# A change to a kernel

A Trainium2 kernel in Tile. Each change is traced through the code before it is run; then its result is given, and at the end why.

## The inputs

From the reference program:

~~~python
D_MODEL = 1024
BATCH = 1
SEQ = 256
DEPTH = 1
D_MIX = D_MODEL
NSA_HEADS = 8
NSA_KV_GROUPS = 2
NSA_HEAD_DIM = 64
NSA_HPG = NSA_HEADS // NSA_KV_GROUPS
CMP_BLOCK = 32
CMP_STRIDE = 16
CMP_HIDDEN = 256
SLC_BLOCK = 64
SLC_TOPK = 8
WINDOW = 512
FORCE_SCORE = 1e4
GLA_HEADS = 4
GLA_DK = 64
GLA_DV = 128
GLA_GATE_RANK = 16
GLA_TAU = 16.0
GLA_CHUNK = 64
ROPE_THETA = 500000.0
ROT_DIM = NSA_HEAD_DIM // 4
D_FF = 2816
CONV_W = 3
EPS = 1e-6
Q_BLOCK = 64
NEG = -1e30
NSA_Q_W = NSA_HEADS * NSA_HEAD_DIM
NSA_KV_W = NSA_KV_GROUPS * NSA_HEAD_DIM
GLA_QK_W = GLA_HEADS * GLA_DK
GLA_V_W = GLA_HEADS * GLA_DV
IN_SPLITS = [NSA_Q_W, 6 * NSA_KV_W, 3 * NSA_HEADS, GLA_QK_W, GLA_QK_W, GLA_V_W, GLA_GATE_RANK, GLA_V_W]
D_IN = sum(IN_SPLITS)
GRID_W = 64
D_CONV = 1024
CONV_WIDTH = 3
N_HEADS = 8
N_KV_HEADS = 2
HEAD_DIM = 128
AXIS_DIM = HEAD_DIM // 2
ROPE_THETA_2 = 10000.0
Q_BLOCK_2 = 128
D_Q = N_HEADS * HEAD_DIM
D_KV = N_KV_HEADS * HEAD_DIM
N_GROUPS = 8
EXPERTS_PER_GROUP = 8
def setup_inputs(seed=0):
    out = dict(first_inputs(seed))
    for name, value in second_inputs(seed + 1).items():
        if name != "x":
            out[name + "_2"] = value
    return out
def setup_inputs(seed=0):
    import zlib
    import numpy as np
    out = dict(_drawn_inputs(seed))
    spreads = {}
    factors = {'nsa_q_norm': 3.837,
     'nsa_k_norm': 4.188,
     'cmp_pos_k': 5.382,
     'norm1_g_2': 2.675,
     'q_norm_g_2': 8.0,
     'k_norm_g_2': 8.0,
     'norm2_g_2': 3.097}
    for name, (base, spread) in spreads.items():
        noise = np.random.default_rng([zlib.crc32(name.encode()), seed]).standard_normal(out[name].shape)
        drawn = base * np.exp(spread * noise) if base else spread * noise
        out[name] = __import__('jax').numpy.asarray(drawn.astype(out[name].dtype))
    for name, factor in factors.items():
        out[name] = (out[name] * factor).astype(out[name].dtype)
    return out
~~~

## The kernel

This version passes the check below. Parts that the changes do not touch are left out, as marked.

~~~python
from contextlib import ExitStack
import numpy as np
import concourse.bass as bass
import concourse.tile as tile
from concourse import mybir
from concourse._compat import with_exitstack
F32 = mybir.dt.float32
F32R = mybir.dt.float32r
BF = mybir.dt.bfloat16
I32 = mybir.dt.int32
AF = mybir.ActivationFunctionType
OP = mybir.AluOpType
AX = mybir.AxisListType
S, D = 256, 1024
EPS = 1e-6
NEG = -1e30
DFF = 2816
NE, DE = 64, 512
SLOTS = 32
RSQRT_MAGIC = float(0x5F3759DF)
def _consts():
    f = np.float32
# ... lines 23 to 33 left out
    def rope(t):
        a = (t.astype(f)[..., None] * inv).astype(f)
        cs, sn = np.cos(a).astype(f), np.sin(a).astype(f)
        return np.concatenate([cs, cs], -1), np.concatenate([-sn, sn], -1)
# ... lines 38 to 55 left out
CST, CLAY = _consts()
# ... lines 57 to 61 left out
PCOLS = _o
# ... lines 63 to 66 left out
RCOLS = _o
def _pack(inp):
    col = lambda a: np.asarray(a).reshape(-1, 128).T
    pe = lambda a: np.asarray(a)[0].reshape(16, 2, 64).transpose(1, 2, 0).reshape(128, 16)
    cw = np.asarray(inp["conv_w"])[0].reshape(3, 44, 128).transpose(2, 1, 0).reshape(128, 132)
    cw2 = np.asarray(inp["conv_w_2"])[0].reshape(3, 8, 128).transpose(2, 1, 0).reshape(128, 24)
    par = np.concatenate([col(inp["attn_norm"]), col(inp["ffn_norm"]), col(inp["norm1_g_2"]), col(inp["norm2_g_2"]),
                          cw, col(inp["conv_b"]), cw2, pe(inp["cmp_pos_k"]), pe(inp["cmp_pos_v"])], 1)
    r = lambda a: np.asarray(a).reshape(-1)
    row = np.concatenate([r(inp["nsa_q_norm"]), r(inp["nsa_k_norm"]), r(inp["gla_out_norm"]), r(inp["q_norm_g_2"]),
                          r(inp["k_norm_g_2"]), r(inp["norm2_g_2"])])[None]
    wg2 = np.concatenate([np.asarray(inp["gla_w_gate2"])[0], np.asarray(inp["gla_b_gate"])], 0)
    return np.ascontiguousarray(par), np.ascontiguousarray(row), np.ascontiguousarray(wg2)
@with_exitstack
def block_kernel(ctx: ExitStack, tc: tile.TileContext, A, out, dbg=None, stop=None):
    nc = tc.nc
    dbg = dbg or {}
    consts = ctx.enter_context(tc.tile_pool(name="consts", bufs=1))
    res = ctx.enter_context(tc.tile_pool(name="res", bufs=1))
    NR = 4
    ring = ctx.enter_context(tc.tile_pool(name="ring", bufs=NR))
    def dump(name, t):
        if name in dbg:
            nc.sync.dma_start(dbg[name], t)
    def load_raw(w, c0, n, name, k0=0, nk=8):
        t = ring.tile([128, nk, n], F32, name=name, tag="w")
        nc.sync.dma_start(t, w[k0 * 128:(k0 + nk) * 128, c0:c0 + n].rearrange("(k p) n -> p k n", p=128))
        return t
    dense = ExitStack()
    hla = dense.enter_context(tc.tile_pool(name="hla", bufs=4))
    xpool = dense.enter_context(tc.tile_pool(name="xpool", bufs=1))
    hlp = [[(hla, 4)], 0]
    def split(src, name, pool=None):
        sh = list(src.shape)
        if pool is None:
# ... lines 102 to 107 left out
            hi = pool.tile(sh, F32R, name=name + "h", tag="hi")
            lo = pool.tile(sh, F32R, name=name + "l", tag="lo")
        else:
            hi = pool.tile(sh, F32R, name=name + "h")
            lo = pool.tile(sh, F32R, name=name + "l")
        nc.scalar.activation(hi, src, AF.Copy)
        nc.vector.tensor_sub(lo, src, hi.bitcast(F32))
        return hi, lo
    def load_k(w, c0, n, name, k0=0, nk=8):
        out_, per = [], 1024 // n
        for k in range(k0, k0 + nk, 2 * per):
            raw = load_raw(w, c0, n, name, k, 2 * per)
            out_ += [(k + j * per, split(raw[:, j * per:(j + 1) * per], name)) for j in range(2)]
        return out_
    def load_c(w, c0, n, name):
        out_ = []
        for c in range(c0, c0 + n, 256):
            raw = load_raw(w, c, 256, name)
            out_ += [split(raw[:, :, j * 128:(j + 1) * 128], name) for j in range(2)]
        return out_
    xres = res.tile([128, 2, D], F32, name="xres")
    h1 = res.tile([128, 2, D], F32, name="h1")
    ident = consts.tile([128, 128], F32, name="ident")
    nc.scalar.dma_start(ident, A["ident"])
    par = consts.tile([128, PCOLS], F32, name="par")
# ... lines 133 to 135 left out
    cst = consts.tile([128, CST.shape[1]], F32, name="cst")
    def cc(k):
        o, n = CLAY[k]
        return cst[:, o:o + n]
    def pp(k):
        o, n = PLAY[k]
        return par[:, o:o + n]
    def rr(k):
        o, n = RLAY[k]
        return row[:, o:o + n]
    identb = consts.tile([128, 128], BF, name="identb")
    negb = consts.tile([128, 128], BF, name="negb")
    cmpb = consts.tile([128, 2, 16], BF, name="cmpb")
    beforeb = consts.tile([128, 128], BF, name="beforeb")
    onesb = consts.tile([128, 128], BF, name="onesb")
    def rsqrt_mean(ss, n, width, name):
        p = ss.shape[0]
        v = small.tile([p, n], F32, name=name + "v")
        nc.vector.tensor_scalar(v, ss, 1.0 / width, EPS, op0=OP.mult, op1=OP.add)
        y = small.tile([p, n], F32, name=name + "y")
        t = small.tile([p, n], F32, name=name + "t")
# ... lines 157 to 162 left out
        return y
    def copy(i, o, a, scale=None):
        if i % 2:
            nc.scalar.activation(o, a, AF.Copy, scale=1.0 if scale is None else scale)
        elif scale is None:
            nc.vector.tensor_copy(o, a)
        else:
            nc.vector.tensor_scalar(o, a, scale, None, op0=OP.mult)
    def gained_T(src, gain, pt_of, xp=None, half=None):
        hi, lo = xp or (xpool.tile([128, 8, S], F32R, name="xh"), xpool.tile([128, 8, S], F32R, name="xl"))
        for k2 in range(4) if half is None else (2 * half, 2 * half + 1):
            pt = pt_of()
            for k in range(2):
# ... lines 176 to 178 left out
            for k in range(2):
                kt = 2 * k2 + k
                p = pt[:, k * 256:k * 256 + 256]
                nc.scalar.activation(hi[:, kt], p, AF.Copy, scale=gain[:, kt:kt + 1])
                nc.vector.scalar_tensor_tensor(lo[:, kt], p, gain[:, kt:kt + 1], hi[:, kt].bitcast(F32),
                                               op0=OP.mult, op1=OP.subtract)
        return hi, lo
    def rstd_of(src, junk, name):
        sh = small.tile([128, 2, 2], F32, name=name + "sh")
        ss = small.tile([128, 2], F32, name=name + "ss")
        for h in range(2):
            for t in range(2):
                s = slice(h * 512, (h + 1) * 512)
                nc.scalar.activation(junk[:, s], src[:, t, s], AF.Square, accum_out=sh[:, h, t:t + 1])
        nc.vector.tensor_add(ss, sh[:, 0], sh[:, 1])
        return rsqrt_mean(ss, 2, D, name)
    def row_of(col, pool, pt_of, name):
        p = pt_of()
        for t in range(2):
            nc.tensor.matmul(p[:, t * 128:(t + 1) * 128], col[:, t:t + 1].to_broadcast([128, 128]), ident, start=True, stop=True)
        r = pool.tile([128, S], F32, name=name)
        nc.vector.tensor_copy(r, p[:, :S])
        return r
    def tokmm(o, xp, t, pieces, first=True, last=True):
        for j, (k0, wp) in enumerate(pieces):
            nk = wp[0].shape[1]
            n = 0
            for a, b in ((0, 0), (1, 0), (0, 1)):
                for k in range(nk):
                    nc.tensor.matmul(o, xp[a][:, k0 + k, t * 128:(t + 1) * 128], wp[b][:, k], start=(first and j == 0 and n == 0),
                                     stop=(last and j == len(pieces) - 1 and n == 3 * nk - 1))
                    n += 1
    def featmm(o, wp, xp, nk=8):
        n = 0
        for a, b in ((0, 0), (1, 0), (0, 1)):
            for k in range(nk):
                nc.tensor.matmul(o, wp[b][:, k], xp[a][:, k], start=(n == 0), stop=(n == 3 * nk - 1))
                n += 1
    TILE = dict(reuse_waits="tile")
    HL1 = 2
    w_in = A["w_in"]
    m1 = ExitStack()
    late = m1.enter_context(tc.tile_pool(name="late", bufs=1))
    small = m1.enter_context(tc.tile_pool(name="small1", bufs=2))
    mix = m1.enter_context(tc.tile_pool(name="mix", bufs=1))
    hlb = m1.enter_context(tc.tile_pool(name="hl1", bufs=HL1))
    hlp[0] = [(hla, 4), (hlb, HL1)]
    psum = m1.enter_context(tc.tile_pool(name="psum1", bufs=1, space=bass.MemoryType.PSUM))
    def pf(name="pf"):
        return psum.tile([128, 512], F32, name=name, tag="f", bufs=3)
    def pc_(name="pc"):
        return psum.tile([128, 512], F32, name=name, tag="c", bufs=2)
    def pt_(name="pt"):
        return psum.tile([128, 512], F32, name=name, tag="t", bufs=2)
    def po_(name="po"):
        return psum.tile([128, 512], F32, name=name, tag="o", bufs=1)
    xp = gained_T(xres, pp("attn_norm"), pf)
    cT = mix.tile([128, 2, S], F32, name="cT", tag="eT", bufs=2)
    pcv = pf()
    for i in range(2):
        raw = ring.tile([128, 8, 128], F32, name="w_cmp", tag="w")
        nc.sync.dma_start(raw, w_in[:, 512 + 128 * i:640 + 128 * i].rearrange("(k p) n -> p k n", p=128))
        featmm(pcv[:, i * 256:(i + 1) * 256], split(raw, "w_cmp"), xp)
    rstd = rstd_of(xres, h1[:, 1], "n1")
    row = mix.tile([128, 640], F32, name="row")
    nc.scalar.dma_start(row, A["row"][:, :640].to_broadcast([128, 640]))
    w_gg = mix.tile([128, 8, 48], F32, name="w_gg")
    nc.gpsimd.memset(w_gg, 0.0)
    nc.scalar.dma_start(w_gg[:, :, 0:24], w_in[:, 1280:1304].rearrange("(k p) n -> p k n", p=128))
    nc.scalar.dma_start(w_gg[:, :, 32:48], w_in[:, 2328:2344].rearrange("(k p) n -> p k n", p=128))
    wg2 = mix.tile([17, 256], F32, name="wg2")
    nc.scalar.dma_start(wg2, A["wg2"])
    w2c = mix.tile([128, 2, 2, 64], F32, name="w2c")
    nc.scalar.dma_start(w2c[:, 0], A["cmp_w2_k"].rearrange("(k p) n -> p k n", p=128))
    nc.scalar.dma_start(w2c[:, 1], A["cmp_w2_v"].rearrange("(k p) n -> p k n", p=128))
    qg = late.tile([128, 2, 8, 64], F32, name="qg", tag="qg_og")
    qsq = h1[:, 0].rearrange("p (t h d) -> p t h d", t=2, h=8)
    kg = mix.tile([128, 2, 4, 64], F32, name="kg", tag="kg_kdk")
    ksqq = mix.tile([128, 2, 4, 64], F32, name="ksqq", tag="ksqq_la")
    vv = mix.tile([128, 2, 4, 64], F32, name="vv")
    gt = mix.tile([128, 2, 8, 3], F32, name="gt")
    pqs = [pf(), pf()]
    wq = load_k(w_in, 0, 512, "w_q")
    nc.sync.dma_start(cst, A["cst"])
    nc.gpsimd.tensor_copy(identb, ident)
    nc.gpsimd.tensor_copy(negb, cc("negm"))
    nc.gpsimd.tensor_copy(cmpb, cc("cmpm").rearrange("p (t n) -> p t n", t=2))
    nc.gpsimd.tensor_copy(beforeb, cc("before"))
    nc.gpsimd.memset(onesb, 1.0)
    for pc in wq:
        for t in range(2):
            tokmm(pqs[t], xp, t, [pc], first=(pc[0] == 0), last=(pc[0] == 6))
    rrow = row_of(rstd, mix, pc_, "rrow1")
    rr2 = rrow[:, None, :].to_broadcast([128, 2, S])
    nc.vector.tensor_mul(cT, pcv.rearrange("p (i t) -> p i t", i=2), rr2)
    for t in range(2):
        pq = pqs[t]
        pq8 = pq.rearrange("p (h d) -> p h d", h=8)
        nc.scalar.activation(qsq[:, t], pq8, AF.Square, scale=rstd[:, t:t + 1])
        nc.vector.scalar_tensor_tensor(qg[:, t], pq8, rstd[:, t:t + 1], rr("qg")[:, None, :].to_broadcast([128, 8, 64]),
                                       op0=OP.mult, op1=OP.mult)
    pks = [pf(), pf()]
    for pc in load_k(w_in, 768, 512, "w_kv"):
        for t in range(2):
            tokmm(pks[t], xp, t, [pc], first=(pc[0] == 0), last=(pc[0] == 6))
    ggp = split(w_gg, "w_gg", pool=mix)
    for t in range(2):
        pk = pks[t]
        pk4 = pk.rearrange("p (b c g d) -> p b c g d", b=2, c=2, g=2)
        nc.scalar.activation(ksqq[:, t].rearrange("p (b g) d -> p b g d", b=2), pk4[:, :, 0], AF.Square, scale=rstd[:, t:t + 1])
        for b in range(2):
            nc.vector.scalar_tensor_tensor(kg[:, t, 2 * b:2 * b + 2], pk4[:, b, 0], rstd[:, t:t + 1],
                                           rr("kg")[:, 64 + 64 * b:128 + 64 * b][:, None, :].to_broadcast([128, 2, 64]),
                                           op0=OP.mult, op1=OP.mult)
        nc.scalar.activation(vv[:, t].rearrange("p (b g) d -> p b g d", b=2), pk4[:, :, 1], AF.Copy, scale=rstd[:, t:t + 1])
    pg = pc_()
    featmm(pg[:48, :S], ggp, xp)
    gl = mix.tile([17, S], F32, name="gl")
    nc.gpsimd.memset(gl, 1.0)
    nc.vector.tensor_mul(gl[:16], pg[32:48, :S], rrow[32:48])
    gr = mix.tile([128, S], F32, name="gr", tag="gr_pcT")
# ... lines 300 to 303 left out
        nc.tensor.transpose(pt[:, t * 128:(t + 1) * 128], gr[:, t * 128:(t + 1) * 128], ident)
    nc.scalar.activation(gt.rearrange("p t h c -> p t (h c)"), pt[:, :256].rearrange("p (t c) -> p t c", t=2)[:, :, :24],
                         AF.Tanh, scale=0.5)
    nc.vector.tensor_scalar(gt, gt, 0.5, 0.5, op0=OP.mult, op1=OP.add)
    nc.vector.tensor_mul(gt[:, :, :, 0], gt[:, :, :, 0], cc("cmpok")[:, :, None].to_broadcast([128, 2, 8]))
    qt = mix.tile([128, 2, S], F32, name="qt")
    kt_ = mix.tile([128, 2, S], F32, name="kt_")
    for i, dst in enumerate((qt, kt_)):
        pq = pf()
        for f, wp in enumerate(load_c(w_in, 1304 + 256 * i, 256, "w_gqk")):
            featmm(pq[:, f * 256:(f + 1) * 256], wp, xp)
        copy(i, dst.rearrange("p f t -> p (f t)"), pq)
    def rope1(x, nh, name):
        a = small.tile([128, 2, nh, 16], F32, name=name + "a", bufs=1)
        b = small.tile([128, 2, nh, 16], F32, name=name + "b", bufs=1)
        co = cc("ropec").rearrange("p (t d) -> p t d", t=2)
        si = cc("ropes").rearrange("p (t d) -> p t d", t=2)
        nc.vector.tensor_mul(a, x[:, :, :, 0:16], co[:, :, None, :].to_broadcast([128, 2, nh, 16]))
        nc.vector.tensor_mul(b[:, :, :, 0:8], x[:, :, :, 8:16], si[:, :, None, 0:8].to_broadcast([128, 2, nh, 8]))
        nc.vector.tensor_mul(b[:, :, :, 8:16], x[:, :, :, 0:8], si[:, :, None, 8:16].to_broadcast([128, 2, nh, 8]))
        nc.vector.tensor_add(x[:, :, :, 0:16], a, b)
    qss = small.tile([128, 16], F32, name="qss")
    nc.vector.tensor_reduce(qss, qsq.rearrange("p t h d -> p (t h) d"), axis=AX.X, op=OP.add)
    qrs = rsqrt_mean(qss, 16, 64, "qr")
    kss = small.tile([128, 8], F32, name="kss2")
    nc.vector.tensor_reduce(kss, ksqq.rearrange("p t h d -> p (t h) d"), axis=AX.X, op=OP.add)
    krs = rsqrt_mean(kss, 8, 64, "kr")
    qg3 = qg.rearrange("p t h d -> p (t h) d")
    nc.vector.tensor_mul(qg3, qg3, qrs[:, :, None].to_broadcast([128, 16, 64]))
    kg3 = kg.rearrange("p t h d -> p (t h) d")
    nc.vector.tensor_mul(kg3, kg3, krs[:, :, None].to_broadcast([128, 8, 64]))
    rope1(qg, 8, "rq")
    rope1(kg, 4, "rk")
    kd = h1[:, 1].rearrange("p (t h u d) -> p t h u d", t=2, h=4, u=2)
    for t in range(2):
        nc.scalar.activation(kd[:, t], kg[:, t][:, :, None, :].to_broadcast([128, 4, 2, 64]), AF.Copy)
    qT = mix.tile([128, 4, S], F32, name="qT")
    kT = mix.tile([128, 4, S], F32, name="kT")
    for t in range(2):
        pt = pt_()
        for p in range(4):
            nc.tensor.transpose(pt[:, p * 128:(p + 1) * 128], qg[:, t, 2 * p:2 * p + 2].rearrange("p a d -> p (a d)"), ident)
        nc.scalar.activation(qT[:, :, t * 128:(t + 1) * 128], pt.rearrange("p (a t) -> p a t", a=4), AF.Copy, scale=0.125)
        pt = pt_()
        for p in range(4):
            nc.tensor.transpose(pt[:, p * 128:(p + 1) * 128], kd[:, t, p].rearrange("p a d -> p (a d)"), ident)
        nc.vector.tensor_copy(kT[:, :, t * 128:(t + 1) * 128], pt.rearrange("p (a t) -> p a t", a=4))
    dump("qT", qT)
    dump("kT", kT)
    sel = mix.tile([128, 2, 2, 64], F32, name="sel")
# ... lines 354 to 357 left out
    tb = mix.tile([128, 2, 16, 2, 16], F32, name="tb", tag="tb_amq")
    nc.gpsimd.memset(tb, 0.0)
    for i, pe in enumerate((pp("pe_k"), pp("pe_v"))):
# ... lines 361 to 363 left out
        cd = late.tile([128, 2, 16, 16], F32, name="cd", tag="cd", bufs=2)
        nc.scalar.activation(cd.rearrange("p g a b -> p (g a b)"), pd, AF.Copy)
        for g in range(2):
            for h in range(2):
# ... lines 368 to 381 left out
    hid = mix.tile([128, 128], F32, name="hid")
# ... lines 383 to 385 left out
    hidT = mix.tile([128, 2, 2, 2, 16], F32, name="hidT")
    nc.vector.tensor_copy(hidT.rearrange("p a b c d -> p (a b c d)"), pt[:, :128])
    hv = mix.tile([128, 2, 2, 4, 16], F32, name="hv")
# ... lines 389 to 396 left out
    vc = mix.tile([128, 8, 64], F32, name="vc")
    vr = small.tile([128, 64], F32, name="vr", bufs=1)
    nc.scalar.activation(vr, pv[:, 0:64], AF.Copy)
    nc.gpsimd.tensor_mul(vc, vr[:, None, :].to_broadcast([128, 8, 64]),
                         cc("hmask")[:, :, None].to_broadcast([128, 8, 64]))
    kc = small.tile([32, 64], F32, name="kc", bufs=1)
    ksq = small.tile([32, 64], F32, name="ksq", bufs=1)
    kss = small.tile([32, 1], F32, name="kss")
# ... lines 405 to 407 left out
    ra = small.tile([32, 16], F32, name="kra")
    rb = small.tile([32, 2, 8], F32, name="krb")
# ... lines 410 to 413 left out
    kcd = small.tile([128, 2, 64], F32, name="kcd", bufs=1)
# ... lines 415 to 418 left out
    kcT = mix.tile([128, 2, 2, 16], F32, name="kcT")
    kct = small.tile([128, 2, 16], F32, name="kct")
# ... lines 421 to 423 left out
    mixh = late.tile([128, 8, S], F32R, name="mixh")
    mixl = late.tile([128, 8, S], F32R, name="mixl")
    def put_mix(k0, n, cols, p):
        nc.scalar.activation(mixh[:, k0:k0 + n, cols], p, AF.Copy)
        nc.vector.tensor_sub(mixl[:, k0:k0 + n, cols], p, mixh[:, k0:k0 + n, cols].bitcast(F32))
    la = mix.tile([128, 2, 256], F32, name="la", tag="ksqq_la")
    py = pf()
    for t in range(2):
        nc.tensor.matmul(py[:, t * 256:(t + 1) * 256], gl[:, t * 128:(t + 1) * 128], wg2, start=True, stop=True)
    e = mix.tile([128, 512], F32, name="gle", tag="eT", bufs=2)
    nc.scalar.activation(e, py, AF.Abs)
    nc.scalar.activation(e, e, AF.Exp, scale=-1.0)
    nc.scalar.activation(e, e, AF.Ln, bias=1.0)
    nc.vector.scalar_tensor_tensor(la.rearrange("p t f -> p (t f)"), py, 0.0, e, op0=OP.min, op1=OP.subtract)
    bT = mix.tile([128, 2, S], F32, name="bT")
    pb_ = pf()
    for f in range(2):
        for t in range(2):
            nc.tensor.matmul(pb_[:, f * 256 + t * 128:f * 256 + (t + 1) * 128], la[:, t, f * 128:(f + 1) * 128], cc("tri"),
                             start=True, stop=True)
    nc.vector.tensor_copy(bT.rearrange("p f t -> p (f t)"), pb_)
    b4 = bT.rearrange("p f (c i) -> p (f c) i", i=64)
    def decays(name, kind):
        e = mix.tile([128, 2, S], F32, name=name, tag="eT", bufs=2)
        src, sc_ = bT, (1.0 if kind == 0 else -1.0) / 16
        if kind == 2:
            nc.gpsimd.tensor_sub(e.rearrange("p f (c i) -> p (f c) i", i=64), b4, b4[:, :, 63:64].to_broadcast([128, 8, 64]))
            src = e
        nc.scalar.activation(e, src, AF.Exp, scale=sc_)
        nc.gpsimd.tensor_mul(e, e, rr2)
        return e
    dec = mix.tile([128, 8], F32, name="dec")
    nc.scalar.activation(dec[:, :, None], b4[:, :, 63:64], AF.Exp, scale=1.0 / 16)
    nc.vector.scalar_tensor_tensor(qt, qt, 0.125, decays("e0", 0), op0=OP.mult, op1=OP.mult)
    kdT = late.tile([128, 2, S], F32, name="kdT", tag="cd", bufs=2)
    nc.vector.tensor_mul(kdT, kt_, decays("e2", 2))
    nc.vector.tensor_mul(kt_, kt_, decays("e1", 1))
    pcT = mix.tile([128, S], F32, name="pcT", tag="gr_pcT")
    ptc = pt_("ptc")
    for t in range(2):
# ... lines 464 to 470 left out
        mx = small.tile([128, 8], F32, name="cmx")
        nc.vector.tensor_reduce(mx, sc3, axis=AX.X, op=OP.max)
        pc = mix.tile([128, 8, 16], F32, name="pc", bufs=2)
        nc.vector.tensor_sub(pc, sc3, mx[:, :, None].to_broadcast([128, 8, 16]))
        nc.scalar.activation(pc, pc, AF.Exp)
        sm = small.tile([128, 8], F32, name="csm")
        nc.vector.tensor_reduce(sm, pc, axis=AX.X, op=OP.add)
        nc.vector.reciprocal(sm, sm)
        nc.vector.tensor_mul(sm, sm, gt[:, t, :, 0])
        nc.vector.tensor_mul(pc, pc, sm[:, :, None].to_broadcast([128, 8, 16]))
        nc.tensor.transpose(ptc[:, t * 128:(t + 1) * 128], pc.rearrange("p h n -> p (h n)"), ident)
    nc.scalar.activation(pcT, ptc[:, :256], AF.Copy)
    kdk = mix.tile([128, 2, 256], F32, name="kdk", tag="kg_kdk")
    pt = pf()
    for t in range(2):
        for f in range(2):
            nc.tensor.transpose(pt[:, t * 256 + f * 128:t * 256 + (f + 1) * 128], kdT[:, f, t * 128:(t + 1) * 128], ident)
    nc.scalar.activation(kdk.rearrange("p t f -> p (t f)"), pt, AF.Copy)
    gv = h1[:, 0].rearrange("p (t v) -> p t v", t=2)
    go = h1[:, 1].rearrange("p (t v) -> p t v", t=2)
    for c0, dst in ((1816, gv), (2344, go)):
        pqs = [pf(), pf()]
        for pc in load_k(w_in, c0, 512, "w_gvo"):
            for t in range(2):
                tokmm(pqs[t], xp, t, [pc], first=(pc[0] == 0), last=(pc[0] == 6))
        for t in range(2):
            pq = pqs[t]
            nc.scalar.activation(dst[:, t], pq, AF.Copy if dst is gv else AF.Silu, scale=rstd[:, t:t + 1])
    st = [None]
    for c in range(3):
        t, hf = divmod(c, 2)
        hs = slice(hf * 64, hf * 64 + 64)
        pd = pf()
        for f in range(2):
            nc.tensor.matmul(pd[:, f * 256:(f + 1) * 256], kdk[hs, t, f * 128:(f + 1) * 128], gv[hs, t, f * 256:(f + 1) * 256],
                             start=True, stop=True)
        s_new = mix.tile([128, 2, 128], F32, name=f"st{c}")
        for f in range(2):
            for a in range(2):
                r = slice(a * 64, a * 64 + 64)
                src = pd[r, f * 256 + a * 128:f * 256 + (a + 1) * 128]
                if c == 0:
                    nc.vector.tensor_copy(s_new[r, f], src)
                else:
                    nc.vector.scalar_tensor_tensor(s_new[r, f], st[c][r, f], dec[r, f * 4 + c:f * 4 + c + 1], src,
                                                   op0=OP.mult, op1=OP.add)
        st.append(s_new)
    og = late.tile([128, 2, 4, 128], F32, name="og", tag="qg_og")
    for t in range(2):
        amq = mix.tile([128, 2, 2, 2, 128], F32, name="amq", tag="tb_amq")
        am, osq = amq[:, 0], amq[:, 1]
        for a in range(2):
            r = slice(a * 64, a * 64 + 64)
            pa = pf()
            for f in range(2):
                nc.tensor.matmul(pa[:, f * 128:(f + 1) * 128], kt_[r, f, t * 128:(t + 1) * 128],
# ... lines 527 to 529 left out
        for a in range(2):
            r = slice(a * 64, a * 64 + 64)
            pa = pf()
            for f in range(2):
                h = 2 * f + a
                o = pa[:, f * 128:(f + 1) * 128]
                nc.tensor.matmul(o, am[:, a, f], gv[:, t, h * 128:(h + 1) * 128], start=True, stop=False, skip_group_check=True)
                for hf in range(2):
                    c = 2 * t + hf
# ... lines 539 to 544 left out
        oss = small.tile([128, 4], F32, name="oss")
        nc.vector.tensor_reduce(oss, osq.rearrange("p f a d -> p (f a) d"), axis=AX.X, op=OP.add)
        ors = rsqrt_mean(oss, 4, 128, "or")
        nc.gpsimd.tensor_mul(go[:, t].rearrange("p (h d) -> p h d", h=4), go[:, t].rearrange("p (h d) -> p h d", h=4),
                             rr("gla_out")[:, None, :].to_broadcast([128, 4, 128]))
        for h in range(4):
            nc.vector.scalar_tensor_tensor(og[:, t, h], og[:, t, h], ors[:, h:h + 1], go[:, t, h * 128:(h + 1) * 128],
                                           op0=OP.mult, op1=OP.mult)
        pt = pf()
        for h in range(4):
            nc.tensor.transpose(pt[:, h * 128:(h + 1) * 128], og[:, t, h], ident)
        put_mix(4, 4, slice(t * 128, (t + 1) * 128), pt.rearrange("p (h t) -> p h t", h=4))
    for p in range(4):
        po = po_()
        for t in range(2):
# ... lines 560 to 572 left out
            for a in range(2):
                h = 2 * p + a
                sc = scs[a]
                mx = small.tile([128, 2], F32, name="smx", bufs=4)
                nc.vector.tensor_reduce(mx, sc.rearrange("p (b k) -> p b k", b=2)[:, :, :nk], axis=AX.X, op=OP.max, negate=True)
                pb = mix.tile([128, 2, 256], F32, name="pb", bufs=2)
                sm = small.tile([128, 2], F32, name="ssm", bufs=4)
# ... lines 580 to 591 left out
                pT = mix.tile([128, 4, 128], F32, name="pT", bufs=2)
                copy(a, pT[:, :nb].rearrange("p a b -> p (a b)"), pt[:, :nb * 128])
                pts.append(pT)
            for i in range(-1, nb):
                for a in range(2):
                    h = 2 * p + a
                    o = po[a * 64:(a + 1) * 64, t * 128:(t + 1) * 128]
                    if i < 0:
                        nc.tensor.matmul(o, vc[:, h], pcT[:, t * 128:(t + 1) * 128], start=True, stop=False,
                                         skip_group_check=True, tile_position=(0, a * 64))
                    else:
                        b, k = divmod(i, t + 1)
                        nc.tensor.matmul(o, vv[:, k, 2 * b + g], pts[a][:, i], start=False, stop=(i == nb - 1),
# ... lines 605 to 607 left out
    dump("mixT", mixh.bitcast(F32))
    accs = [[pf("acc"), pf("acc")], [pf("acc"), pc_("acc")]]
    def add_h1(n):
        for q in range(2):
            for t in range(2):
                c = slice(n * 512 + q * 256, n * 512 + (q + 1) * 256)
                nc.vector.tensor_add(h1[:, t, c], accs[n][t][:, q * 256:(q + 1) * 256], xres[:, t, c])
    for k0 in (4, 0):
        for n in range(2):
            for pc in load_k(A["w_out"], n * 512, 512, "w_out", k0=k0, nk=4):
                for t in range(2):
                    tokmm(accs[n][t], (mixh, mixl), t, [pc], first=(pc[0] == 4), last=(pc[0] == 2))
            if k0 == 0:
                add_h1(n)
    hp = None
    for half in range(2):
        hp = gained_T(h1, pp("ffn_norm"), pt_, hp, half)
    m1.close()
    dump("h1", h1)
    if stop == "mix":
        return dense.close()
    m2 = ExitStack()
    hlb = m2.enter_context(tc.tile_pool(name="hl2", bufs=6, **TILE))
    hlp[0] = [(hlb, 6), (hla, 4)]
    hlp[1] = 0
    small = m2.enter_context(tc.tile_pool(name="small2", bufs=2, **TILE))
    ff = m2.enter_context(tc.tile_pool(name="ff", bufs=1, **TILE))
    wk = m2.enter_context(tc.tile_pool(name="wkf", bufs=4, **TILE))
    psum = m2.enter_context(tc.tile_pool(name="psum2", bufs=1, space=bass.MemoryType.PSUM, **TILE))
    def pf(name="pf"):
        return psum.tile([128, 512], F32, name=name, tag="f", bufs=4)
    cw = pp("conv_w").rearrange("p (c j) -> p c j", j=3)
    cb = pp("conv_b")
    acc = [psum.tile([128, 512], F32, name=f"acc{i}") for i in range(4)]
    NCH = DFF // 128
    LAG = 2
    raws, rawd, gps = {}, {}, {}
    def up_split(ch):
        if ch % 2 == 0:
            raws[ch // 2] = [load_raw(A["w_up"], u * DFF + ch * 128, 256, f"w_up{u}") for u in range(2)]
        c = ch % 2
        return [split(raws[ch // 2][u][:, :, c * 128:(c + 1) * 128], f"w_up{u}") for u in range(2)]
    def down(ch):
        if ch % 2 == 0:
            rawd[0] = load_raw(A["w_down"], 0, D, "w_down", k0=ch, nk=2)
        wd = split(rawd[0][:, ch % 2:ch % 2 + 1], "w_down")
        gp = gps.pop(ch)
        for h in range(2):
            for t in range(2):
                for i, (a, b_) in enumerate(((0, 0), (1, 0), (0, 1))):
                    nc.tensor.matmul(acc[2 * t + h], gp[a][:, t * 128:(t + 1) * 128], wd[b_][:, 0, h * 512:(h + 1) * 512],
                                     start=(ch == 0 and i == 0), stop=(ch == NCH - 1 and i == 2))
    def up_mm(ch, cur):
        pu = pf()
        for kh in range(2):
            for u in range(2):
                for i, (a, b_) in enumerate(((0, 0), (1, 0), (0, 1))):
                    for k in range(4 * kh, 4 * kh + 4):
                        nc.tensor.matmul(pu[:, u * 256:(u + 1) * 256], cur[u][b_][:, k], hp[a][:, k],
                                         start=(kh == 0 and u == 0 and i == 0 and k == 0), stop=(i == 2 and k == 7),
                                         skip_group_check=True)
        return pu
    pus = [up_mm(ch, up_split(ch)) for ch in range(2)]
    rstd = rstd_of(h1, ff.tile([128, D], F32, name="junk2"), "n2")
    rrow = row_of(rstd, ff, pf, "rrow2")
    rr2 = rrow[:, None, :].to_broadcast([128, 2, S])
    nxt = up_split(2)
    for ch in range(NCH):
        if ch < 2:
            pu = pus[ch]
        else:
            cur, nxt = nxt, (up_split(ch + 1) if ch + 1 < NCH else None)
            pu = up_mm(ch, cur)
        v = wk.tile([128, 2, S], F32, name="v")
        nc.vector.tensor_mul(v, pu.rearrange("p (u t) -> p u t", u=2), rr2)
        us = []
        for u in range(2):
            k = u * NCH + ch
            uc = wk.tile([128, S], F32, name=f"uc{u}")
            nc.scalar.activation(uc, v[:, u], AF.Identity, scale=cw[:, k, 2:3], bias=cb[:, k:k + 1])
            nc.vector.scalar_tensor_tensor(uc[:, 1:], v[:, u, :255], cw[:, k, 1:2], uc[:, 1:], op0=OP.mult, op1=OP.add)
            nc.vector.scalar_tensor_tensor(uc[:, 2:], v[:, u, :254], cw[:, k, 0:1], uc[:, 2:], op0=OP.mult, op1=OP.add)
            us.append(uc)
        nc.scalar.activation(us[0], us[0], AF.Silu)
        g = wk.tile([128, S], F32, name="g")
        nc.gpsimd.tensor_mul(g, us[0], us[1])
        gh = wk.tile([128, S], F32R, name="gh")
        gl_ = wk.tile([128, S], F32R, name="gl")
        nc.scalar.activation(gh, g, AF.Copy)
        nc.gpsimd.tensor_sub(gl_, g, gh.bitcast(F32))
        gps[ch] = (gh, gl_)
# ... lines 699 to 703 left out
    for q in range(4):
        for t in range(2):
            s = slice(q * 256, (q + 1) * 256)
            nc.vector.tensor_add(h2[:, t, s], acc[2 * t + q // 2][:, q % 2 * 256:(q % 2 + 1) * 256], h1[:, t, s])
    m2.close()
    dump("h2", h2)
# ... lines 710 to 712 left out
    small = m3.enter_context(tc.tile_pool(name="small3", bufs=2, **TILE))
    mx3 = m3.enter_context(tc.tile_pool(name="m3", bufs=1, **TILE))
    wk = m3.enter_context(tc.tile_pool(name="wk3", bufs=2, **TILE))
    hlb = m3.enter_context(tc.tile_pool(name="hl3", bufs=2, **TILE))
    hlp[0] = [(hlb, 2), (hla, 4)]
    hlp[1] = 0
    psum = m3.enter_context(tc.tile_pool(name="psum3", bufs=1, space=bass.MemoryType.PSUM, **TILE))
    def pf(name="pf"):
        return psum.tile([128, 512], F32, name=name, tag="f", bufs=4)
    def pc_(name="pc"):
        return psum.tile([128, 512], F32, name=name, tag="c", bufs=2)
    def pt_(name="pt"):
        return psum.tile([128, 512], F32, name=name, tag="t", bufs=2)
    w_in2 = A["w_in_2"]
    row2 = wk.tile([128, 2, 128], F32, name="row2", bufs=1)
    nc.scalar.dma_start(row2.rearrange("p a d -> p (a d)"), A["row"][:, 384:640].to_broadcast([128, 256]))
    up = gained_T(h2, pp("norm1"), pf)
    q2 = mx3.tile([128, 2, 8, 128], F32, name="q2", tag="q2_ml")
    k2 = wk.tile([128, 2, 2, 128], F32, name="k2", bufs=1)
    q2s = h1.rearrange("p t (h d) -> p t h d", h=8)
    k2s = wk.tile([128, 2, 2, 128], F32, name="k2s", bufs=1)
    v2 = wk.tile([128, 2, 2, 128], F32, name="v2", bufs=1)
    for j in (2, 0, 1):
        pos = [pf(), pf()]
        for pc in load_k(w_in2, 3072 + 512 * j, 512, "w_qkv"):
            for t in range(2):
                tokmm(pos[t], up, t, [pc], first=(pc[0] == 0), last=(pc[0] == 6))
        if j == 2:
            rstd = rstd_of(h2, wk.tile([128, D], BF, name="junk3", bufs=1), "n3")
        for t in range(2):
            po = pos[t]
            nh = 4 if j < 2 else 2
            p3 = po[:, :nh * 128].rearrange("p (h d) -> p h d", h=nh)
            dst, dsq, h0, g_ = (q2, q2s, 4 * j, 0) if j < 2 else (k2, k2s, 0, 1)
            nc.scalar.activation(dsq[:, t, h0:h0 + nh], p3, AF.Square, scale=rstd[:, t:t + 1])
            nc.vector.scalar_tensor_tensor(dst[:, t, h0:h0 + nh], p3, rstd[:, t:t + 1],
                                           row2[:, g_][:, None, :].to_broadcast([128, nh, 128]), op0=OP.mult, op1=OP.mult)
            if j == 2:
                nc.scalar.activation(v2[:, t].rearrange("p h d -> p (h d)"), po[:, 256:512], AF.Copy, scale=rstd[:, t:t + 1])
    rrow = row_of(rstd, mx3, pf, "rrow3")
    rrow2 = mx3.tile([128, S], F32, name="rrow3sq")
    nc.vector.tensor_mul(rrow2, rrow, rrow)
# ... lines 755 to 757 left out
    qT2 = mx3.tile([128, 8, S], F32, name="qT2", tag="q2_mh")
    kT2 = wk.tile([128, 2, S], F32, name="kT2", bufs=1)
    for x, xs, nh, xT, nm in ((k2, k2s, 2, kT2, "rk2"), (q2, q2s, 8, qT2, "rq2")):
        ss = small.tile([128, 2 * nh], F32, name=nm + "ss")
        nc.vector.tensor_reduce(ss, xs.rearrange("p t h d -> p (t h) d"), axis=AX.X, op=OP.add)
        rs = rsqrt_mean(ss, 2 * nh, 128, nm)
        for t in range(2):
# ... lines 765 to 772 left out
            for h0 in range(0, nh, 4):
# ... lines 774 to 777 left out
                copy(t, xT[:, h0:h0 + n, t * 128:(t + 1) * 128], pt[:, :n * 128].rearrange("p (a t) -> p a t", a=n),
                     scale=None if nh == 2 else 128.0 ** -0.5)
    oh_ = mx3.tile([128, 8, S], F32R, name="oh_")
    ol_ = mx3.tile([128, 8, S], F32R, name="ol_")
    for h in range(8):
        g = h // 4
        sc = pc_()
        pb = wk.tile([128, 2, 256], F32, name="pb2", bufs=2)
        mx = small.tile([128, 2], F32, name="mx2", bufs=4)
        sm = small.tile([128, 2], F32, name="sm2", bufs=4)
# ... lines 788 to 799 left out
        pT = wk.tile([128, 2, 256], F32, name="pT2", bufs=2)
        copy(h, pT.rearrange("p a b -> p (a b)"), pt)
        po = pc_()
        for k in range(2):
            nc.tensor.matmul(po[:, :256], v2[:, k, g], pT[:, k], start=(k == 0), stop=(k == 1))
        nc.scalar.activation(oh_[:, h], po[:, :256], AF.Copy)
        nc.vector.tensor_sub(ol_[:, h], po[:, :256], oh_[:, h].bitcast(F32))
    op_ = (oh_, ol_)
    czh = mx3.tile([128, 8, S], F32R, name="czh")
    czl = mx3.tile([128, 8, S], F32R, name="czl")
    cw2 = pp("conv_w2").rearrange("p (c j) -> p c j", j=3)
    for b in range(4):
        p1s = [pf(), pf()]
        p2 = pf()
        for i, c0 in enumerate((1024, 2048)):
            for c, wp in enumerate(load_c(w_in2, c0 + 256 * b, 256, "w_ccx")):
                featmm(p1s[c][:, i * 256:(i + 1) * 256], wp, up)
        for c, wp in enumerate(load_c(w_in2, 256 * b, 256, "w_cb")):
            featmm(p2[:, c * 256:(c + 1) * 256], wp, up)
        for c in range(2):
            ch = 2 * b + c
            p1 = p1s[c]
            u = wk.tile([128, S], F32, name="cu")
            z = wk.tile([128, S], F32, name="cz")
            nc.vector.tensor_mul(u, p1[:, :256], rrow2)
            nc.vector.tensor_mul(u, p1[:, 256:], u)
            nc.scalar.activation(z, u, AF.Copy, scale=cw2[:, ch, 1:2])
            nc.vector.scalar_tensor_tensor(z[:, 1:], u[:, :255], cw2[:, ch, 0:1], z[:, 1:], op0=OP.mult, op1=OP.add)
            nc.vector.scalar_tensor_tensor(z[:, :255], u[:, 1:], cw2[:, ch, 2:3], z[:, :255], op0=OP.mult, op1=OP.add)
            nc.gpsimd.tensor_mul(z, z, rrow)
            nc.vector.tensor_mul(z, p2[:, c * 256:(c + 1) * 256], z)
            nc.scalar.activation(czh[:, ch], z, AF.Copy)
            nc.gpsimd.tensor_sub(czl[:, ch], z, czh[:, ch].bitcast(F32))
    czp = (czh, czl)
    mh = mx3.tile([128, 8, S], F32R, name="mh", tag="q2_mh")
    ml = mx3.tile([128, 8, S], F32R, name="ml", tag="q2_ml")
    for b in range(4):
        p1s, p2s = [pf(), pf()], [pf(), pf()]
        for i, (w, c0, xin, dst) in enumerate(((w_in2, 4608, up, p1s), (w_in2, 5632, up, p1s), (A["w_conv_out_2"], 0, czp, p2s),
                                               (A["w_attn_out_2"], 0, op_, p2s))):
            for c, wp in enumerate(load_c(w, c0 + 256 * b, 256, f"w_g{i}")):
                featmm(dst[c][:, (i % 2) * 256:(i % 2 + 1) * 256], wp, xin)
        for c in range(2):
            ch = 2 * b + c
            sg = wk.tile([128, 2, S], F32, name="sg")
            nc.vector.tensor_mul(sg, p1s[c].rearrange("p (u t) -> p u t", u=2), rr2)
            nc.scalar.activation(sg, sg, AF.Tanh, scale=0.5)
            nc.gpsimd.tensor_scalar(sg, sg, 0.5, 0.5, op0=OP.mult, op1=OP.add)
            nc.vector.tensor_mul(sg, p2s[c].rearrange("p (u t) -> p u t", u=2), sg)
            m = wk.tile([128, S], F32, name="m")
            nc.gpsimd.tensor_add(m, sg[:, 0], sg[:, 1])
            nc.scalar.activation(mh[:, ch], m, AF.Copy)
            nc.gpsimd.tensor_sub(ml[:, ch], m, mh[:, ch].bitcast(F32))
    h3 = h1
    for n in range(2):
        pos = [pf(), pf()]
        for pc in load_k(A["w_o_2"], n * 512, 512, "w_o"):
            for t in range(2):
                tokmm(pos[t], (mh, ml), t, [pc], first=(pc[0] == 0), last=(pc[0] == 6))
        for t in range(2):
            c = slice(n * 512, (n + 1) * 512)
# ... lines 861 to 867 left out
    ring2 = ctx.enter_context(tc.tile_pool(name="ring2", bufs=NR2, **TILE))
    small = ctx.enter_context(tc.tile_pool(name="small4", bufs=1, **TILE))
    mo = ctx.enter_context(tc.tile_pool(name="mo", bufs=1, **TILE))
    wk = ctx.enter_context(tc.tile_pool(name="wk4", bufs=2, **TILE))
    psum = ctx.enter_context(tc.tile_pool(name="psum4", bufs=1, space=bass.MemoryType.PSUM, **TILE))
    def ps(name="ps"):
        return psum.tile([128, 512], F32, name=name, tag="f", bufs=4)
    n_exp = [0]
    def load_exp(w, k0, nk, name):
        p, tag = (ring, "w") if n_exp[0] % (NR + NR2) < NR else (ring2, "w2")
        n_exp[0] += 1
        n = w.shape[1]
        t = p.tile([128, nk, n], F32, name=name, tag=tag)
        nc.sync.dma_start(t, w[k0 * 128:(k0 + nk) * 128].rearrange("(k p) n -> p k n", p=128))
        return t
    hf = xres
    wr = mo.tile([128, 8, 72], F32, name="wr")
    g2row = wk.tile([128, D], F32, name="g2row", tag="y")
# ... lines 886 to 888 left out
    fT = [wk.tile([128, 8, 128], F32, name="fT", tag="xg") for _ in range(2)]
    for k2 in range(4):
        for t in range(2):
# ... lines 892 to 894 left out
            for k in range(2):
                kt = 2 * k2 + k
                gain = pp("norm2")[:, kt:kt + 1]
                if k:
                    nc.scalar.activation(fT[t][:, kt], pt[:, 128:256], AF.Copy, scale=gain)
                else:
                    nc.vector.tensor_scalar(fT[t][:, kt], pt[:, :128], gain, None, op0=OP.mult)
    rstd = rstd_of(h3, hf[:, 1], "n4")
    lg = mo.tile([128, 2, 72], F32, name="lg")
    for t in range(2):
        po = ps()
        for k in range(8):
            nc.tensor.matmul(po[:, :72], fT[t][:, k], wr[:, k], start=(k == 0), stop=(k == 7))
        nc.vector.tensor_scalar(lg[:, t], po[:, :72], rstd[:, t:t + 1], None, op0=OP.mult)
    for t in range(2):
        nc.vector.scalar_tensor_tensor(hf[:, t], h3[:, t], rstd[:, t:t + 1], g2row, op0=OP.mult, op1=OP.mult)
    dump("lg", lg)
    iota = cc("iota")
# ... lines 913 to 915 left out
    gm = small.tile([128, 2], F32, name="gm")
    goh = small.tile([128, 2, 8], F32, name="goh")
    gix = small.tile([128, 2], F32, name="gix")
# ... lines 919 to 923 left out
    rm = small.tile([128, 2, 64], F32, name="rm")
    top = small.tile([128, 2, 8], F32, name="top")
    tix = small.tile([128, 2, 8], mybir.dt.uint32, name="tix")
    tif = small.tile([128, 2, 2], F32, name="tif")
# ... lines 928 to 935 left out
    E1 = mo.tile([128, 2, 64], F32, name="E1")
    E2 = mo.tile([128, 2, 64], F32, name="E2")
    Em = mo.tile([128, 2, 64], F32, name="Em")
    Eb = mo.tile([128, 2, 64], BF, name="Eb")
# ... lines 940 to 947 left out
    rk = mo.tile([128, 2, 64], F32, name="rk")
# ... lines 949 to 953 left out
    ge = small.tile([128, 2, 8], F32, name="ge")
    nc.vector.tensor_sub(ge, gl8, gm[:, :, None].to_broadcast([128, 2, 8]))
    nc.scalar.activation(ge, ge, AF.Exp)
    pgs = small.tile([128, 2], F32, name="pgs")
    nc.vector.tensor_reduce(pgs, ge, axis=AX.X, op=OP.add)
    we = small.tile([128, 2], F32, name="we")
    nc.vector.tensor_sub(we, top[:, :, 1], top[:, :, 0])
    nc.scalar.activation(we, we, AF.Exp)
    w1_ = small.tile([128, 2], F32, name="w1_")
    nc.vector.scalar_tensor_tensor(w1_, we, 1.0, pgs, op0=OP.add, op1=OP.mult)
    nc.vector.reciprocal(w1_, w1_)
    w2_ = small.tile([128, 2], F32, name="w2_")
    nc.vector.tensor_mul(w2_, we, w1_)
    Wm = mo.tile([128, 2, 64], F32, name="Wm")
# ... lines 968 to 970 left out
    most = mo.tile([128, 1], F32, name="most")
    nc.vector.tensor_reduce(most, pr[:, 128:192], axis=AX.X, op=OP.max)
    most_i = mo.tile([128, 1], I32, name="most_i")
# ... lines 974 to 977 left out
    oacc = [psum.tile([128, 512], F32, name=f"oacc{i}") for i in range(4)]
    for b4_ in range(NE // 4):
        oh = wk.tile([128, 2, 4, 32], F32, name="oh")
# ... lines 981 to 983 left out
        xg = wk.tile([128, 8, 128], F32, name="xg")
# ... lines 985 to 991 left out
        for i in range(4):
# ... lines 993 to 998 left out
            sw = wk.tile([128, 2, 4, 32], F32, name="sw")
# ... lines 1000 to 1005 left out
            swT = wk.tile([128, 2, 128], F32, name="swT")
            nc.scalar.activation(swT.rearrange("p t k -> p (t k)"), pt[:, :256], AF.Copy)
            ph = ps()
            for k in range(8):
# ... lines 1010 to 1014 left out
            a = wk.tile([128, 128], F32, name="a")
            nc.scalar.activation(a, ph[:, 0:128], AF.Silu)
            nc.vector.tensor_mul(a, ph[:, 128:256], a)
            pt = ps()
            nc.tensor.transpose(pt[:, :128], a, ident)
            aT = wk.tile([128, 128], F32, name="aT")
            nc.vector.tensor_copy(aT, pt[:, :128])
            y = wk.tile([128, D], F32, name="y")
# ... lines 1023 to 1037 left out
    with tc.If(most_r > SLOTS):
        ecur = mo.tile([128, 1], F32, name="ecur")
        nc.vector.memset(ecur, 0.0)
        with tc.For_i(0, NE) as e:
            wo = {}
            for src, nk, n in (("w1_2", 4, DE), ("w3_2", 4, DE), ("w2_2", 2, D)):
                wo[src] = [ring2.tile([128, nk, n], F32, name="wo", tag="w2") for _ in range(2)]
# ... lines 1045 to 1047 left out
            rke = wk.tile([128, 2], F32, name="rke")
            wme = wk.tile([128, 2], F32, name="wme")
            jk = wk.tile([128, 64], F32, name="jk")
            for t in range(2):
                for src, dst in ((rk, rke), (Wm, wme)):
                    nc.vector.scalar_tensor_tensor(jk, iota[:, 0:64], ecur, src[:, t], op0=OP.is_equal, op1=OP.mult,
                                                   accum_out=dst[:, t:t + 1])
            nc.vector.tensor_scalar(ecur, ecur, 1.0, None, op0=OP.add)
            for r in range(2):
                nc.vector.tensor_scalar(rke, rke, -float(SLOTS if r == 0 else 128), None, op0=OP.add)
                so = wk.tile([128, 2, 128], F32, name="so", tag="oh")
                sw = wk.tile([128, 2, 128], F32, name="swo", tag="sw")
# ... lines 1060 to 1062 left out
                xg = wk.tile([128, 8, 128], F32, name="xgo", tag="xg")
# ... lines 1064 to 1074 left out
                aa = wk.tile([128, 2, 512], F32, name="ao", tag="y")
# ... lines 1076 to 1086 left out
                swT = wk.tile([128, 2, 128], F32, name="swTo", tag="swT")
                nc.scalar.activation(swT.rearrange("p t k -> p (t k)"), pt[:, :256], AF.Copy)
                for h in range(2):
# ... lines 1090 to 1093 left out
                    y = wk.tile([128, 512], F32, name="yo", tag="y")
# ... lines 1095 to 1101 left out
_BIG = ["x", "w_in", "cmp_w1_k", "cmp_w2_k", "cmp_w1_v", "cmp_w2_v", "w_out", "w_up", "w_down", "w_in_2", "w_conv_out_2",
        "w_attn_out_2", "w_o_2", "w_group_2", "w_router_2", "w1_2", "w3_2", "w2_2"]
def arrays_of(inputs):
    par, row, wg2 = _pack(inputs)
    a = {"ident": np.eye(128, dtype=np.float32), "cst": CST, "par": par, "row": row, "wg2": wg2}
    for n in _BIG:
        v = np.ascontiguousarray(inputs[n])
        a[n] = v.reshape(v.shape[1:])
    return a
def kernel(**inputs):
    import concourse.bacc as bacc
    from concourse.bass_utils import run_bass_kernel_spmd
    arrays = arrays_of(inputs)
    nc = bacc.Bacc("TRN2", target_bir_lowering=False, num_devices=1)
    A = {n: nc.dram_tensor("in_" + n, a.shape, mybir.dt.from_np(a.dtype), kind="ExternalInput").ap() for n, a in arrays.items()}
    out = nc.dram_tensor("out_0_dram", (S, D), F32, kind="ExternalOutput").ap()
    with tile.TileContext(nc) as tc:
        block_kernel(tc, A, out)
    r = run_bass_kernel_spmd(nc, [{"in_" + n: a for n, a in arrays.items()}], core_ids=[0])
    return r.results[0]["out_0_dram"].reshape(1, S, D)
~~~

## The check

Each version is built for the chip and then run in the instruction-level simulator with its race detector on. The run must end, and the outputs must be finite and agree with the reference within bounds. A version can fail by a data race, a semaphore race, a deadlock, NaN or inf, wrong values, a read of memory that it has not written, or a refusal by the build. The simulator fills memory that was never written with NaN and refuses most reads of bytes that still belong to an earlier tile. Tile gives a tile its slot at its first write; tiles of one tag take their slots in the order in which the code first writes them, while other ready work may be reordered; a deadlock over slots is found when the kernel is built. The race detector takes semaphore waits and drains, with what follows from them, as order. Queue order serves between TensorE's matmuls and transposes, except in the row-tile case below; on another engine it does not order a compute instruction's write after an earlier compute instruction's read, whatever the distance. It also counts as data races, when nothing orders them, two engines on one PSUM bank and 32-partition quadrant, reads included; two matmuls from different row tiles of one tiling mode into one bank and quadrant; and two Pool instructions in which different Q7 cores both read or both write the same 16 partitions, the cores being counted from each operand's start partition. A wait on an engine's compute instruction covers its earlier compute instructions. Most reads of SBUF or PSUM bytes last written under another tensor's name are refused, padding included.

## Change 1, to the kernel above

~~~diff
--- before.py
+++ after.py
@@ -313,6 +313,15 @@
         for f, wp in enumerate(load_c(w_in, 1304 + 256 * i, 256, "w_gqk")):
             featmm(pq[:, f * 256:(f + 1) * 256], wp, xp)
         copy(i, dst.rearrange("p f t -> p (f t)"), pq)
+    gv = h1[:, 0].rearrange("p (t v) -> p t v", t=2)
+    go = h1[:, 1].rearrange("p (t v) -> p t v", t=2)
+    def gvo(c0, dst, func):
+        pqs = [pf(), pf()]
+        for pc in load_k(w_in, c0, 512, "w_gvo"):
+            for t in range(2):
+                tokmm(pqs[t], xp, t, [pc], first=(pc[0] == 0), last=(pc[0] == 6))
+        for t in range(2):
+            nc.scalar.activation(dst[:, t], pqs[t], func, scale=rstd[:, t:t + 1])
     def rope1(x, nh, name):
         a = small.tile([128, 2, nh, 16], F32, name=name + "a", bufs=1)
         b = small.tile([128, 2, nh, 16], F32, name=name + "b", bufs=1)
@@ -337,6 +346,7 @@
     kd = h1[:, 1].rearrange("p (t h u d) -> p t h u d", t=2, h=4, u=2)
     for t in range(2):
         nc.scalar.activation(kd[:, t], kg[:, t][:, :, None, :].to_broadcast([128, 4, 2, 64]), AF.Copy)
+    gvo(1816, gv, AF.Copy)
     qT = mix.tile([128, 4, S], F32, name="qT")
     kT = mix.tile([128, 4, S], F32, name="kT")
     for t in range(2):
@@ -435,6 +445,7 @@
     nc.scalar.activation(e, e, AF.Exp, scale=-1.0)
     nc.scalar.activation(e, e, AF.Ln, bias=1.0)
     nc.vector.scalar_tensor_tensor(la.rearrange("p t f -> p (t f)"), py, 0.0, e, op0=OP.min, op1=OP.subtract)
+    gvo(2344, go, AF.Silu)
     bT = mix.tile([128, 2, S], F32, name="bT")
     pb_ = pf()
     for f in range(2):
@@ -486,16 +497,6 @@
         for f in range(2):
             nc.tensor.transpose(pt[:, t * 256 + f * 128:t * 256 + (f + 1) * 128], kdT[:, f, t * 128:(t + 1) * 128], ident)
     nc.scalar.activation(kdk.rearrange("p t f -> p (t f)"), pt, AF.Copy)
-    gv = h1[:, 0].rearrange("p (t v) -> p t v", t=2)
-    go = h1[:, 1].rearrange("p (t v) -> p t v", t=2)
-    for c0, dst in ((1816, gv), (2344, go)):
-        pqs = [pf(), pf()]
-        for pc in load_k(w_in, c0, 512, "w_gvo"):
-            for t in range(2):
-                tokmm(pqs[t], xp, t, [pc], first=(pc[0] == 0), last=(pc[0] == 6))
-        for t in range(2):
-            pq = pqs[t]
-            nc.scalar.activation(dst[:, t], pq, AF.Copy if dst is gv else AF.Silu, scale=rstd[:, t:t + 1])
     st = [None]
     for c in range(3):
         t, hf = divmod(c, 2)
~~~

### Trace

1. Hunks in order.
   - H1 adds views `gv` = `h1[:, 0]` and `go` = `h1[:, 1]`, and a closure `gvo` (two `pf()` tiles, `load_k`, `tokmm`, two ACT activations into `h1`).
   - H2 calls `gvo(1816, gv, AF.Copy)` after the `kd` copies and before the `qT`/`kT` transposes.
   - H3 calls `gvo(2344, go, AF.Silu)` after `la` is written and before `bT`.
   - H4 removes the old views and loop between `kdk` and the state loop. Shapes, tags and column offsets are unchanged.

2. Names. `gvo` reads `xp`, `rstd`, `w_in`, `pf` and `load_k` from the enclosing function at call time. Both calls come before `rstd = rstd_of(h1, ...)`, the new `def pf` of the second phase and `m1.close()`. So `rstd` is the "n1" tile, written long before by `rstd_of(xres, h1[:, 1], "n1")`, and `xp` is the `gained_T` pair. `pqs` and `pc` become locals of `gvo`. The outer `pc` is assigned afresh by `pc = mix.tile([128, 8, 16], ...)`. No printed later line reads the removed loop's `pq`, `pqs`, `c0` or `dst` before assigning it.

3. Is `h1[:, 0]` still in use when `gv` is written? `qsq` is the other name for it. Its writers are `nc.scalar.activation(qsq[:, t], pq8, AF.Square, ...)` for t = 0, 1; its printed reader is `nc.vector.tensor_reduce(qss, qsq.rearrange(...))`. That reduce precedes `gvo(1816, ...)` in the code. Both names are views of one tile, so the write after read is tracked between VectorE and ScalarE. The new `gv` bytes are 512 floats for each t, exactly the old extents. Closed by the `qss` line.

4. Is `h1[:, 1]` still in use when `go` is written? `kd` occupies it from `nc.scalar.activation(kd[:, t], ...)`. H2 comes directly after that but writes only `h1[:, 0]`, elements 0 to 1023 of each partition; `kd` is 1024 to 2047. The readers of `kd` are the transposes `kd[:, t, p]`, t = 0, 1 and p = 0..3, all before H3. The Silu write therefore waits for TensorE's reads through Tile's dependency. The earlier junk use of `h1[:, 1]` has no reader. This one closes by placement: swapping the two calls would have destroyed `kd`.

5. Does anything overwrite `gv` or `go` before use? The printed lines from H2 to the state loop allocate or write, among others, `qT`, `kT`, `sel`, `tb`, `cd`, `hid`, `vc`, `kc`, `la`, `bT`, `dec`, `kdT`, `pcT`, `kdk`; all have their own tiles. The first reads are `gv[hs, t, ...]` in the `pd` matmuls and `go[:, t]` in the GpSimd multiply; `add_h1` writes `h1` only after them. Lines 354–357, 361–363, 368–381, 383–423 and 464–470 are only partly printed, so they are not guessed at.

6. PSUM slots, tag "f", three slots. Before H2 the last printed holders are the two `pq` of the gqk loop, each emptied by `copy(i, dst..., pq)`. H2 takes two and its activations release them, waiting only on the `qss` reduce, whose inputs come from earlier work. Before H3, `py` holds one slot; its last reader, the `scalar_tensor_tensor` into `la`, is above H3. So H3 takes two slots with `py` already finishing, and `pb_` follows. At most three are wanted at once, and no printed "f" tile opened before either call is read after it. There is no cycle through this tag.

7. Weight slots. For n = 512, `per` = 2; the loop runs k = 0 and 4, making two raw tiles of [128, 4, 512], against four ring slots. Each gives two splits: k = 0, 2, 4, 6, four hi/lo pairs against 4 + 2 in `hlp`. The first `tokmm` has `first=True` at k = 0 and the last stops at k = 6. Each pair is consumed for both t before the call ends, so nothing spans calls. Each split remains a complete write and use; the choice inside `split` is partly left out.

8. Banks and operands. Each `pqs[t]` fills a whole 2 KiB bank with one group of accumulation, `start` once, so no second group shares its bits (the Trainium skill's PSUM page puts `first_mm` clearing at bank × quadrant). The activations read PSUM, write SBUF fp32, and take `rstd[:, t:t + 1]` as a [128, 1] scale: legal for ScalarE. The Silu falls after Ln and before Exp; the skill's ScalarE page says a load is placed before every activation needing one, so this costs table loads only.

9. Other tags. Neither call draws from "eT", "cd", "qg_og" or "tb_amq", so those orders stand. SBUF totals do not grow: `gv`, `go` are views.

10. Weighing: no fault was followed to a failure. The riskiest new access is the `go` write over `kd`, closed by the `kT` transposes standing above H3; next is the `gv` write over `qsq`, closed by the `qss` reduce. What remains is unseen use of `h1` in omitted lines. The forecast is that the version passes with identical arithmetic.

Verdict before the run: it passes the check (chance of passing: 88 in 100).

### Result

The version passed the check.

## Why change 1 passed

A near version produced NaN or inf:

~~~text
NonfiniteError: qry_640 has 69 nan elements, 3.369140625%
~~~

From that version to this one:

~~~diff
--- before.py
+++ after.py
@@ -323,5 +323,4 @@
         for t in range(2):
             nc.scalar.activation(dst[:, t], pqs[t], func, scale=rstd[:, t:t + 1])
-    gvo(1816, gv, AF.Copy)
     def rope1(x, nh, name):
         a = small.tile([128, 2, nh, 16], F32, name=name + "a", bufs=1)
@@ -348,4 +347,5 @@
     for t in range(2):
         nc.scalar.activation(kd[:, t], kg[:, t][:, :, None, :].to_broadcast([128, 4, 2, 64]), AF.Copy)
+    gvo(1816, gv, AF.Copy)
     qT = mix.tile([128, 4, S], F32, name="qT")
     kT = mix.tile([128, 4, S], F32, name="kT")
~~~

The place where this could most easily have broken is `h1[:, 0]`, which carries two meanings: `qsq`, the squared queries, and then `gv`. `nc.vector.tensor_reduce(qss, qsq.rearrange("p t h d -> p (t h) d"), axis=AX.X, op=OP.add)` must read the squares first. Here `gvo(1816, gv, AF.Copy)` stands after that reduce and after the `kd` copies, so Tile makes the write wait for the read.

The near version made the same call before `def rope1`, hence above the reduce. Tile follows the written order, so the reduce would wait for `gv` and sum signed values, not squares. A sum can then be negative, and `rsqrt_mean(qss, 16, 64, "qr")` takes the inverse root of it. The message fits: `y = small.tile([p, n], F32, name=name + "y")` with name "qr" gives `qry`, [128, 16], 2048 elements, and 69/2048 is 3.369140625%. How the omitted root steps turn a negative input into NaN is not printed; that part is likely.

The other shared half is `h1[:, 1]`: the `kd` transposes stand above `gvo(2344, go, AF.Silu)`. Swapping those two was not run. The rule, a view must not be rewritten before its last reader in code order, comes from the code and Tile's dependency tracking.

On a chip. No chip run of this version is shown, and a pass in the simulator leaves that open.

The trace in hindsight. Step 3 decided it: it names `qsq` as the other view of `h1[:, 0]`, and its closing line, the `qss` reduce, is the line the near version crossed. Step 4 closes the `kd` half by placement. Step 6 is false in one detail: "waiting only on the qss reduce"; the activations also wait for the `tokmm` matmuls into `pqs` and read `rstd`. The slot conclusion stands. Step 10 ranks the `go` over `kd` write first and `gv` over `qsq` next; the only run with a fault shows the latter. Steps 5 and 7 left omitted lines and `split` open; the pass settles, for the simulator, that no omitted line upsets `h1` and that the version with the moved splits builds.

To carry over. When a write into a reused buffer is moved earlier, list every view of those bytes and check that the last reader of the old contents still stands above the moved write; Tile keeps the written order, so a misplaced write gives bad values, here NaN, and not a race.
